# Moving the gate-column transposes and their evacuation from the shared scratch bank to a projection accumulator, one unit later

A Trainium2 kernel in raw Bass, reviewed for correctness before it was run.

## The reference

~~~python
import jax
import jax.numpy as jnp
from jax import lax
import numpy as np
D_MODEL = 1024
BATCH = 1
SEQ = 256
DEPTH = 1
D_MIX = 2 * D_MODEL
EPS = 1e-6
NEG_INF = -1e30
ATT_WIDTH = D_MIX // 4
ATT_HEAD_DIM = 64
ATT_HEADS = ATT_WIDTH // ATT_HEAD_DIM
MOBA_BLOCK = 256
MOBA_TOPK = 3
MOBA_Q_CHUNK = 32
SSM_WIDTH = D_MIX // 2
SSM_HEAD_DIM = 64
SSM_HEADS = SSM_WIDTH // SSM_HEAD_DIM
SSM_GROUPS = 2
SSM_STATE = 128
SSM_CONV = 4
SSM_CHUNK = 128
SSM_CONV_DIM = SSM_WIDTH + 2 * SSM_GROUPS * SSM_STATE
MLSTM_WIDTH = D_MIX // 4
MLSTM_HEAD_DIM = 128
MLSTM_HEADS = MLSTM_WIDTH // MLSTM_HEAD_DIM
MLSTM_CONV = 4
MLSTM_CHUNK = 128
FFN_HIDDEN = 11 * D_MODEL // 4
FFN_CONV = 3
PROJ_SIZES = (ATT_WIDTH, ATT_WIDTH, ATT_WIDTH,
              SSM_WIDTH, SSM_CONV_DIM, SSM_HEADS,
              2 * MLSTM_WIDTH, MLSTM_WIDTH, MLSTM_WIDTH,
              MLSTM_HEADS, MLSTM_HEADS)
P_IN = sum(PROJ_SIZES)
kernel_name = "hybrid_moba_ssd_mlstm_convglu"
def rmsnorm(x, w):
    xf = x.astype(jnp.float32)
    y = xf * lax.rsqrt(jnp.mean(xf * xf, axis=-1, keepdims=True) + EPS)
    return (y * w.astype(jnp.float32)).astype(x.dtype)
def causal_dwconv(x, w, b):
    k_width, chans = w.shape
    y = lax.conv_general_dilated(x, w[:, None, :].astype(x.dtype), window_strides=(1,),
                                 padding=[(k_width - 1, 0)],
                                 dimension_numbers=('NWC', 'WIO', 'NWC'),
                                 feature_group_count=chans)
    return y + b.astype(x.dtype)
def split_columns(t, sizes):
    offs = np.cumsum(np.array(sizes))[:-1]
    return jnp.split(t, [int(o) for o in offs], axis=-1)
def moba_attention(q, k, v):
    bsz, seq, heads, dh = q.shape
    n_blocks = -(-seq // MOBA_BLOCK)
    n_gate = max(n_blocks, MOBA_TOPK)
    pad = n_blocks * MOBA_BLOCK - seq
    q = q.transpose(0, 2, 1, 3)
    k = jnp.pad(k.transpose(0, 2, 1, 3), ((0, 0), (0, 0), (0, pad), (0, 0)))
    v = jnp.pad(v.transpose(0, 2, 1, 3), ((0, 0), (0, 0), (0, pad), (0, 0)))
    k_blocks = k.reshape(bsz, heads, n_blocks, MOBA_BLOCK, dh)
    v_blocks = v.reshape(bsz, heads, n_blocks, MOBA_BLOCK, dh)
    k_mean = jnp.mean(k_blocks.astype(jnp.float32), axis=3)
    k_mean = jnp.pad(k_mean, ((0, 0), (0, 0), (0, n_gate - n_blocks), (0, 0)))
    n_chunks = seq // MOBA_Q_CHUNK
    q_chunks = jnp.moveaxis(q.reshape(bsz, heads, n_chunks, MOBA_Q_CHUNK, dh), 2, 0)
    b_idx = jnp.arange(bsz)[:, None, None, None]
    h_idx = jnp.arange(heads)[None, :, None, None]
    slot = jnp.arange(MOBA_TOPK + 1)
    is_routed = slot < MOBA_TOPK
    key_off = jnp.arange(MOBA_BLOCK)
    block_ids = jnp.arange(n_gate)
    scale = dh ** -0.5
    def attend_chunk(args):
        qc, c = args
        start = c * MOBA_Q_CHUNK
        own = start // MOBA_BLOCK
        q_pos = start + jnp.arange(MOBA_Q_CHUNK)
        gate = jnp.einsum('bhqd,bhnd->bhqn', qc.astype(jnp.float32), k_mean)
        gate = jnp.where(block_ids < own, gate, NEG_INF)
        _, top_idx = lax.top_k(gate, MOBA_TOPK)
        top_idx = jnp.minimum(top_idx, n_blocks - 1)
        own_idx = jnp.full(top_idx.shape[:-1] + (1,), own, dtype=top_idx.dtype)
        sel = jnp.concatenate([top_idx, own_idx], axis=-1)
        k_sel = k_blocks[b_idx, h_idx, sel]
        v_sel = v_blocks[b_idx, h_idx, sel]
        s = jnp.einsum('bhqd,bhqrkd->bhqrk', qc, k_sel,
                       preferred_element_type=jnp.float32) * scale
        causal = (own * MOBA_BLOCK + key_off)[None, :] <= q_pos[:, None]
        valid = jnp.where(is_routed[None, :, None], (slot < own)[None, :, None],
                          causal[:, None, :])
        p = jax.nn.softmax(jnp.where(valid, s, NEG_INF), axis=(-2, -1))
        return jnp.einsum('bhqrk,bhqrkd->bhqd', p.astype(v_sel.dtype), v_sel)
    out = lax.map(attend_chunk, (q_chunks, jnp.arange(n_chunks)))
    return out.transpose(1, 0, 3, 2, 4).reshape(bsz, seq, heads * dh)
def mamba2_ssd(z, xbc, dt_raw, conv_w, conv_b, dt_bias, a_log, d_skip, norm_w):
    bsz, seq, _ = z.shape
    hpg = SSM_HEADS // SSM_GROUPS
    n_chunks = seq // SSM_CHUNK
    xbc = jax.nn.silu(causal_dwconv(xbc, conv_w, conv_b)).astype(jnp.float32)
    xs, b_in, c_in = jnp.split(xbc, [SSM_WIDTH, SSM_WIDTH + SSM_GROUPS * SSM_STATE], axis=-1)
    xs = xs.reshape(bsz, n_chunks, SSM_CHUNK, SSM_GROUPS, hpg, SSM_HEAD_DIM)
    b_in = b_in.reshape(bsz, n_chunks, SSM_CHUNK, SSM_GROUPS, SSM_STATE)
    c_in = c_in.reshape(bsz, n_chunks, SSM_CHUNK, SSM_GROUPS, SSM_STATE)
    dt = jax.nn.softplus(dt_raw.astype(jnp.float32) + dt_bias.astype(jnp.float32))
    dt = dt.reshape(bsz, n_chunks, SSM_CHUNK, SSM_GROUPS, hpg)
    a = -jnp.exp(a_log.astype(jnp.float32)).reshape(SSM_GROUPS, hpg)
    log_decay = jnp.cumsum(dt * a, axis=2)
    x_dt = xs * dt[..., None]
    causal = jnp.tril(jnp.ones((SSM_CHUNK, SSM_CHUNK), dtype=bool))[:, :, None, None]
    seg = log_decay[:, :, :, None] - log_decay[:, :, None, :]
    decay = jnp.exp(jnp.where(causal, seg, -jnp.inf))
    cb = jnp.einsum('bclgn,bcsgn->bclsg', c_in, b_in)
    y = jnp.einsum('bclsg,bclsge,bcsgep->bclgep', cb, decay, x_dt)
    to_end = jnp.exp(log_decay[:, :, -1:] - log_decay)
    chunk_states = jnp.einsum('bclgn,bclge,bclgep->bcgepn', b_in, to_end, x_dt)
    chunk_decay = jnp.exp(log_decay[:, :, -1])
    def carry_state(state, inp):
        s_chunk, d_chunk = inp
        return state * d_chunk[..., None, None] + s_chunk, state
    init = jnp.zeros((bsz, SSM_GROUPS, hpg, SSM_HEAD_DIM, SSM_STATE), jnp.float32)
    _, start = lax.scan(carry_state, init,
                        (jnp.moveaxis(chunk_states, 1, 0), jnp.moveaxis(chunk_decay, 1, 0)))
    start = jnp.moveaxis(start, 0, 1)
    y = y + jnp.einsum('bclgn,bcgepn,bclge->bclgep', c_in, start, jnp.exp(log_decay))
    y = y + xs * d_skip.astype(jnp.float32).reshape(SSM_GROUPS, hpg)[:, :, None]
    y = y.reshape(bsz, seq, SSM_WIDTH) * jax.nn.silu(z.astype(jnp.float32))
    y = rmsnorm(y.reshape(bsz, seq, SSM_GROUPS, SSM_WIDTH // SSM_GROUPS),
                norm_w.reshape(SSM_GROUPS, SSM_WIDTH // SSM_GROUPS))
    return y.reshape(bsz, seq, SSM_WIDTH).astype(z.dtype)
def mlstm_chunkwise(qk_pre, v, o_pre, i_pre, f_pre, conv_w, conv_b, i_bias, f_bias, norm_w):
    out_dtype = o_pre.dtype
    bsz, seq, _ = v.shape
    n_chunks = seq // MLSTM_CHUNK
    shp = (bsz, n_chunks, MLSTM_CHUNK, MLSTM_HEADS, MLSTM_HEAD_DIM)
    gshp = shp[:-1]
    qk = jax.nn.silu(causal_dwconv(qk_pre, conv_w, conv_b)).astype(jnp.float32)
    q, k = jnp.split(qk, 2, axis=-1)
    q = q.reshape(shp)
    k = k.reshape(shp) * (MLSTM_HEAD_DIM ** -0.5)
    v = v.astype(jnp.float32).reshape(shp)
    log_i = (i_pre.astype(jnp.float32) + i_bias.astype(jnp.float32)).reshape(gshp)
    log_f = jax.nn.log_sigmoid(f_pre.astype(jnp.float32) + f_bias.astype(jnp.float32)).reshape(gshp)
    cum_f = jnp.cumsum(log_f, axis=2)
    tot_f = cum_f[:, :, -1]
    a = tot_f[:, :, None] - cum_f + log_i
    m_loc = jnp.max(a, axis=2)
    w_loc = jnp.exp(a - m_loc[:, :, None])
    c_loc = jnp.einsum('bclh,bclhd,bclhe->bchde', w_loc, v, k)
    n_loc = jnp.einsum('bclh,bclhe->bche', w_loc, k)
    def carry_state(carry, inp):
        c_st, n_st, m_st = carry
        cl, nl, ml, gc = inp
        m_new = jnp.maximum(gc + m_st, ml)
        s_old = jnp.exp(gc + m_st - m_new)
        s_new = jnp.exp(ml - m_new)
        new = (c_st * s_old[..., None, None] + cl * s_new[..., None, None],
               n_st * s_old[..., None] + nl * s_new[..., None],
               m_new)
        return new, carry
    init = (jnp.zeros((bsz, MLSTM_HEADS, MLSTM_HEAD_DIM, MLSTM_HEAD_DIM), jnp.float32),
            jnp.zeros((bsz, MLSTM_HEADS, MLSTM_HEAD_DIM), jnp.float32),
            jnp.zeros((bsz, MLSTM_HEADS), jnp.float32))
    _, (c_start, n_start, m_start) = lax.scan(
        carry_state, init,
        (jnp.moveaxis(c_loc, 1, 0), jnp.moveaxis(n_loc, 1, 0),
         jnp.moveaxis(m_loc, 1, 0), jnp.moveaxis(tot_f, 1, 0)))
    c_start = jnp.moveaxis(c_start, 0, 1)
    n_start = jnp.moveaxis(n_start, 0, 1)
    m_start = jnp.moveaxis(m_start, 0, 1)
    causal = jnp.tril(jnp.ones((MLSTM_CHUNK, MLSTM_CHUNK), dtype=bool))[:, :, None]
    d = cum_f[:, :, :, None] - cum_f[:, :, None, :] + log_i[:, :, None, :]
    d = jnp.where(causal, d, -jnp.inf)
    inter = cum_f + m_start[:, :, None]
    m_row = jnp.maximum(jnp.max(d, axis=3), inter)
    w_intra = jnp.exp(d - m_row[:, :, :, None])
    w_inter = jnp.exp(inter - m_row)
    scores = jnp.einsum('bcthd,bcshd->bctsh', q, k) * w_intra
    num = (jnp.einsum('bctsh,bcshd->bcthd', scores, v)
           + w_inter[..., None] * jnp.einsum('bchde,bcthe->bcthd', c_start, q))
    den = jnp.sum(scores, axis=3) + w_inter * jnp.einsum('bche,bcthe->bcth', n_start, q)
    h = num / jnp.maximum(jnp.abs(den), jnp.exp(-m_row))[..., None]
    h = rmsnorm(h, norm_w.reshape(MLSTM_HEADS, MLSTM_HEAD_DIM))
    h = jax.nn.sigmoid(o_pre.astype(jnp.float32)).reshape(shp) * h
    return h.reshape(bsz, seq, MLSTM_WIDTH).astype(out_dtype)
def conv_glu(h, w_up, conv_w, conv_b, w_down):
    gate, val = jnp.split(jnp.einsum('bsd,df->bsf', h, w_up), 2, axis=-1)
    gate = causal_dwconv(gate, conv_w, conv_b)
    return jnp.einsum('bsf,fd->bsd', jax.nn.gelu(gate, approximate=False) * val, w_down)
def setup_inputs(seed: int = 0) -> dict:
    key = jax.random.key(seed)
    ks = jax.random.split(key, 24)
    f32 = jnp.float32
    def nrm(k, shape, scale):
        return jax.random.normal(k, shape, f32) * scale
    def gain(k, shape):
        return 1.0 + 0.02 * jax.random.normal(k, shape, f32)
    dt0 = jnp.exp(jax.random.uniform(ks[7], (DEPTH, SSM_HEADS), f32,
                                     minval=float(np.log(1e-3)), maxval=float(np.log(1e-1))))
    return {
        "x": jax.random.normal(ks[0], (BATCH, SEQ, D_MODEL), f32),
        "norm1_w": gain(ks[1], (DEPTH, D_MODEL)),
        "w_in": nrm(ks[2], (DEPTH, D_MODEL, P_IN), D_MODEL ** -0.5),
        "q_norm_w": gain(ks[3], (DEPTH, ATT_HEAD_DIM)),
        "k_norm_w": gain(ks[4], (DEPTH, ATT_HEAD_DIM)),
        "ssm_conv_w": nrm(ks[5], (DEPTH, SSM_CONV, SSM_CONV_DIM), SSM_CONV ** -0.5),
        "ssm_conv_b": nrm(ks[6], (DEPTH, SSM_CONV_DIM), 0.02),
        "ssm_dt_bias": dt0 + jnp.log(-jnp.expm1(-dt0)),
        "ssm_a_log": jnp.log(jax.random.uniform(ks[8], (DEPTH, SSM_HEADS), f32, minval=1.0, maxval=16.0)),
        "ssm_d": gain(ks[9], (DEPTH, SSM_HEADS)),
        "ssm_norm_w": gain(ks[10], (DEPTH, SSM_WIDTH)),
        "mlstm_conv_w": nrm(ks[11], (DEPTH, MLSTM_CONV, 2 * MLSTM_WIDTH), MLSTM_CONV ** -0.5),
        "mlstm_conv_b": nrm(ks[12], (DEPTH, 2 * MLSTM_WIDTH), 0.02),
        "mlstm_i_bias": nrm(ks[13], (DEPTH, MLSTM_HEADS), 0.1),
        "mlstm_f_bias": jnp.linspace(3.0, 6.0, MLSTM_HEADS, dtype=f32)[None, :]
                        + nrm(ks[14], (DEPTH, MLSTM_HEADS), 0.02),
        "mlstm_norm_w": gain(ks[15], (DEPTH, MLSTM_WIDTH)),
        "w_out": nrm(ks[16], (DEPTH, D_MIX, D_MODEL), D_MIX ** -0.5),
        "norm2_w": gain(ks[17], (DEPTH, D_MODEL)),
        "ffn_w_up": nrm(ks[18], (DEPTH, D_MODEL, 2 * FFN_HIDDEN), D_MODEL ** -0.5),
        "ffn_conv_w": nrm(ks[19], (DEPTH, FFN_CONV, FFN_HIDDEN), FFN_CONV ** -0.5),
        "ffn_conv_b": nrm(ks[20], (DEPTH, FFN_HIDDEN), 0.02),
        "ffn_w_down": nrm(ks[21], (DEPTH, FFN_HIDDEN, D_MODEL), FFN_HIDDEN ** -0.5),
    }
def reference(x, norm1_w, w_in, q_norm_w, k_norm_w, ssm_conv_w, ssm_conv_b, ssm_dt_bias,
              ssm_a_log, ssm_d, ssm_norm_w, mlstm_conv_w, mlstm_conv_b, mlstm_i_bias,
              mlstm_f_bias, mlstm_norm_w, w_out, norm2_w, ffn_w_up, ffn_conv_w, ffn_conv_b,
              ffn_w_down):
    bsz, seq, _ = x.shape
    for l in range(DEPTH):
        h = rmsnorm(x, norm1_w[l])
        proj = jnp.einsum('bsd,dp->bsp', h, w_in[l])
        (aq, ak, av, z, xbc, dt_raw, m_qk, m_v, m_o, m_i, m_f) = split_columns(proj, PROJ_SIZES)
        head_shape = (bsz, seq, ATT_HEADS, ATT_HEAD_DIM)
        aq = rmsnorm(aq.reshape(head_shape), q_norm_w[l])
        ak = rmsnorm(ak.reshape(head_shape), k_norm_w[l])
        y_att = moba_attention(aq, ak, av.reshape(head_shape))
        y_ssm = mamba2_ssd(z, xbc, dt_raw, ssm_conv_w[l], ssm_conv_b[l], ssm_dt_bias[l],
                           ssm_a_log[l], ssm_d[l], ssm_norm_w[l])
        y_mlstm = mlstm_chunkwise(m_qk, m_v, m_o, m_i, m_f, mlstm_conv_w[l], mlstm_conv_b[l],
                                  mlstm_i_bias[l], mlstm_f_bias[l], mlstm_norm_w[l])
        mix = jnp.concatenate([y_att, y_ssm, y_mlstm], axis=-1)
        x = x + jnp.einsum('bsm,md->bsd', mix, w_out[l])
        h = rmsnorm(x, norm2_w[l])
        x = x + conv_glu(h, ffn_w_up[l], ffn_conv_w[l], ffn_conv_b[l], ffn_w_down[l])
    return x
_drawn_inputs = setup_inputs
def setup_inputs(seed=0):
    import zlib
    import numpy as np
    out = dict(_drawn_inputs(seed))
    spreads = {}
    factors = {'q_norm_w': 8.0,
     'k_norm_w': 8.0,
     'ssm_conv_b': 2.985,
     'ssm_d': 5.652,
     'ssm_norm_w': 4.766,
     'mlstm_conv_b': 8.0,
     'mlstm_i_bias': 8.0,
     'mlstm_norm_w': 8.0,
     'norm2_w': 4.333,
     'ffn_conv_b': 6.151}
    for name, (base, spread) in spreads.items():
        noise = np.random.default_rng([zlib.crc32(name.encode()), seed]).standard_normal(out[name].shape)
        drawn = base * np.exp(spread * noise) if base else spread * noise
        out[name] = jnp.asarray(drawn.astype(out[name].dtype))
    for name, factor in factors.items():
        out[name] = (out[name] * factor).astype(out[name].dtype)
    return out
~~~

## The kernel before

This version passed the check below.

Parts that the change does not touch are left out, as marked.

~~~python
from contextlib import ExitStack
import concourse.bass as bass
from concourse import mybir
F32 = mybir.dt.float32
F32R = mybir.dt.float32r
ACT = mybir.ActivationFunctionType
ALU = mybir.AluOpType
AX = mybir.AxisListType
P = 128
EPS = 1e-6
NEG = -1e30
def columns(D, SH):
    AW, SW = D // 2, D
    MW = D // 2
    o_z = 3 * AW
    o_xbc = o_z + SW
    o_dt = o_xbc + SW + 4 * P
    o_mqk = o_dt + SH
    o_mv = o_mqk + 2 * MW
    o_mo = o_mv + MW
    o_if = o_mo + MW
    GC = 512
    groups = [o_xbc, o_xbc + GC, o_xbc + 2 * GC, o_mqk, o_mqk + GC, o_mv, 0, AW, o_mo, 2 * AW, o_z, o_z + GC]
    return groups, o_dt, o_if
OUT_PAIRS = [0, 12, 14, 2, 4, 6, 8, 10]
def build(nc, A, out):
    _, T, D = A["x"].shape
    NT = T // P
    KD = D // P
    AW, DH = D // 2, 64
    AH = AW // DH
    SW = D
    SH, NG = SW // 64, 2
    MW = D // 2
    MH = MW // P
    FH = A["w_down"].shape[0] * 2
    FC = FH // P
    FJ = FC // 2
    GC = 512
    SCALE_A = DH ** -0.5
    SCALE_M = float(P) ** -0.5
    VA = 132
    assert (T, D, SH, AH, MH) == (256, 1024, 16, 8, 4) and FC % 2 == 0 and FJ % 2 == 1
    GROUPS, _, _ = columns(D, SH)
    NCONV = 5
    G_MV, G_AQ, G_AK, G_MO, G_AV, G_Z = 5, 6, 7, 8, 9, 10
    U_Z = 2 * G_Z
    U_OUT = 2 * len(GROUPS)
    U_FFN = U_OUT + len(OUT_PAIRS)
    POOL_UNITS = (3, 4, 5, 6, 7, 8, 9, 10, 12, U_FFN + 1)
    NR = 3
    with ExitStack() as ctx:
        def sb(name, shape, dt=F32):
            return ctx.enter_context(nc.sbuf_tensor(name, shape, dt))
        def sem(name):
            return ctx.enter_context(nc.semaphore(name))
# ... lines 57 to 109 left out
        EL = xw_b[:, 0:1024].rearrange("p (c l) -> p c l", c=KD)
# ... lines 111 to 127 left out
        pj = [ctx.enter_context(nc.psum_tensor(f"pj{i}", [P, 1024], F32)) for i in range(2)]
        mx = [ctx.enter_context(nc.psum_tensor(f"mx{i}", [P, 1024], F32)) for i in range(2)]
# ... lines 130 to 139 left out
        C_DT, C_LD, C_DTE = (0, 16), (32, 48), 80
        C_G, C_ENM, C_WI = (96, 100), (104, 108), 112
# ... lines 142 to 161 left out
        ld_rows = nc.dram_tensor("ld_rows", [1, SH * T], F32)
        m_rows_d = nc.dram_tensor("m_rows_d", [1, MH * T], F32)
# ... lines 164 to 194 left out
        TAIL = [(0, 0, 512), (0, 512, 512), (1, 0, 512), (1, 512, 256), (1, 768, 256)]
# ... lines 196 to 280 left out
        NCONST = 9
        @block.gpsimd
        def _(pool):
# ... lines 284 to 301 left out
            pool.wait_ge(s.root_inv, 1)
            nc.gpsimd.tensor_scalar(rdiag[:, 0, :], ident[:, :], stat[:, 2:3], None, ALU.mult).then_inc(s.diag0, 1)
            pool.wait_ge(s.w0_in0, 16)
            pool.tensor_copy(whi[:, 0, 0:512], wraw[:, 0, 0:512]).then_inc(s.w0_first, 1)
# ... lines 306 to 331 left out
        def _(act):
            def split(u, slot=None, count=None):
                if slot is None:
                    slot, count = u % NR, landed(u)
# ... lines 336 to 338 left out
                nc.scalar.copy(whi[:, slot, :], wraw[:, slot, :]).then_inc(s.hi_done, 1)
            def row_norm(ready, ssq, ms, rt, col, between=None):
                for t in range(NT):
                    if t and between:
                        split(between)
                    act.wait_ge(*ready[t])
                    nc.scalar.activation(junk, x_sb[:, t, :], ACT.Square,
                                         accum_out=stat[:, col + t:col + t + 1]).then_inc(ssq, 1)
                    act.wait_ge(ms, t + 1)
                    r = stat[:, col + 2 + t:col + 3 + t]
                    nc.scalar.activation(r, r, ACT.Sqrt).then_inc(rt, 1)
            def transposed_hi(ps_sem, hi_sem, dst, pcol, banks, only=None):
                for b in range(banks) if only is None else [only]:
                    act.wait_ge(ps_sem, b + 1)
# ... lines 353 to 376 left out
            def conv_act(g, b):
                act.wait_ge(s.conv_done, 2 * g + b + 1)
                c = (g - 3 if g >= 3 else g) * 4 + 2 * b
                nc.scalar.activation((mqkT if g >= 3 else xbcT)[:, c:c + 2, :], acc[:, b, :, :], ACT.Silu).then_inc(s.conv_act, 1)
# ... lines 381 to 393 left out
            def w_exp():
                act.wait_ge(s.mb_spread, 16)
                act.wait_ge(s.cols_ready, 3)
                for h in range(MH):
                    for c in range(NT):
                        nc.scalar.activation(Wm[:, h, c, :], Wm[:, h, c, :], ACT.Exp, scale=-1.0,
                                             bias=cols[:, C_G[c] + h:C_G[c] + h + 1]).then_inc(s.w_exp, 1)
            def bc_copy():
                act.wait_ge(s.bc_ps, 2)
# ... lines 403 to 410 left out
            def seg_exp(j):
                act.wait_ge((s.ldb_even, s.ldb_odd)[j % 2], 16 * (j // 2 + 1))
                for c in range(NT):
                    for h in range(4):
                        nc.scalar.activation(seg[:, j % 2, c, h, :], seg[:, j % 2, c, h, :], ACT.Exp,
                                             bias=cols[:, C_LD[c] + 4 * j + h:C_LD[c] + 4 * j + h + 1]).then_inc(s.seg_exp, 1)
            def mv_copy():
                group_computed(G_MV)
                nc.scalar.copy(vaug[:, :, :, 0:P],
                               pj[G_MV % 2][:, :].rearrange("p (c h d) -> p c h d", c=NT, h=MH)).then_inc(s.mv_ready, 1)
            def cst_copy():
                act.wait_ge(s.cst_ps, 1)
# ... lines 423 to 426 left out
            def qk_square(g):
                group_computed(g)
                nc.scalar.activation(qk_rows[:, g - G_AQ, :], pj[g % 2][:, :], ACT.Square).then_inc(s.qk_sq, 1)
            def qk_root(i):
                act.wait_ge(s.qk_ms, i + 1)
# ... lines 432 to 437 left out
            def av_copy():
                group_computed(G_AV)
                nc.scalar.copy(v_att, pj[G_AV % 2][:, :].rearrange("p (c n) -> p c n", c=NT)).then_inc(s.av_ready, 1)
            def mo_evac():
                group_computed(G_MO)
                nc.scalar.activation(so, pj[G_MO % 2][:, :].rearrange("p (c n) -> p c n", c=NT), ACT.Sigmoid).then_inc(s.mo_ready, 1)
            def z_table():
                nc.scalar.preload_act_table(ACT.Silu)
# ... lines 446 to 664 left out
        def _(dve):
# ... lines 666 to 674 left out
            def heads(ap, k):
                return ap.unsqueeze(2).to_broadcast([P, ap.shape[1], k])
            def split(u, slot=None):
                if isinstance(u, int) and u in POOL_UNITS:
                    return
                if slot is None:
                    slot = u % NR
                dve.wait_ge(s.hi_done, hi_count(u))
                nc.vector.tensor_tensor(wlo[:, slot, :], wraw[:, slot, :], whi[:, slot, :].bitcast(F32),
                                        ALU.subtract).then_inc(s.lo_done, 1)
            def row_norm(ssq, ms, rt, rows, col, before=None):
                for t in range(NT):
                    if before:
                        before(t)
                    r = stat[:, col + 2 + t:col + 3 + t]
                    dve.wait_ge(ssq, t + 1)
                    nc.vector.tensor_scalar(r, stat[:, col + t:col + t + 1], 1.0 / D, EPS, ALU.mult, ALU.add).then_inc(ms, 1)
                    dve.wait_ge(rt, t + 1)
                    link(nc.vector.reciprocal(r, r))
                    nc.vector.tensor_scalar(xn[:, t, :], x_sb[:, t, :], r, None, ALU.mult).then_inc(rows, 1)
            def transposed_lo(hi_sem, lo_sem, dst_hi, dst_lo, pcol, banks, only=None):
                for b in range(banks) if only is None else [only]:
                    dve.wait_ge(hi_sem, 2 * b + 2)
                    for i in range(2):
# ... lines 699 to 702 left out
            def rows_softplus():
                dve.wait_ge(s.small_ps, 1)
                mark(nc.vector.tensor_scalar(r_u[:, 0, :], bank[0][0:16, 0:T], bias3[0:16, 0:1], None, ALU.add))
                link(nc.vector.tensor_scalar(r_u[:, 1, :], bank[0][32:48, 0:T], -1.0, None, ALU.mult))
                mark(nc.vector.tensor_scalar(r_u[0:4, 1, :], r_u[0:4, 1, :], bias3[0:4, 1:2], None, ALU.subtract))
                link(nc.vector.tensor_scalar(r_li, bank[0][64:68, 0:T], bias3[64:68, 2:3], None, ALU.add))
                nc.vector.scalar_tensor_tensor(out=r_e, in0=r_u, scalar=-1.0, in1=r_u, op0=ALU.mult, op1=ALU.max).then_inc(s.rows_abs, 1)
                dve.wait_ge(s.rows_e, 1)
                nc.vector.tensor_scalar(r_v, r_e, 1.0, None, ALU.add).then_inc(s.rows_v, 1)
                dve.wait_ge(s.rows_v, 1)
                link(nc.vector.scalar_tensor_tensor(out=r_e, in0=r_v, scalar=1.0, in1=r_e, op0=ALU.subtract, op1=ALU.subtract))
                dve.wait_ge(s.rows_l, 1)
                link(nc.vector.tensor_tensor(r_l, r_l, r_e, ALU.subtract))
                link(nc.vector.scalar_tensor_tensor(out=r_u, in0=r_u, scalar=0.0, in1=r_l, op0=ALU.max, op1=ALU.add))
            def rows_scans():
                dve.wait_ge(s.expa_r, 1)
                link(nc.vector.tensor_scalar(r_dta, r_u[:, 0, :], expa[:, 0:1], -1.0, ALU.mult, ALU.mult))
                for c in range(NT):
                    q = slice(c * P, (c + 1) * P)
                    mark(nc.vector.tensor_tensor_scan(ld[:, q], ones[0:16, :], r_dta[:, q], 0.0, ALU.mult, ALU.add))
                    mark(nc.vector.tensor_tensor_scan(r_cumf[:, q], ones[0:4, :], r_u[0:4, 1, q], 0.0, ALU.mult, ALU.subtract))
                settled()
                link(nc.vector.tensor_tensor(r_g, r_li, r_cumf, ALU.subtract))
                link(nc.vector.tensor_tensor_scan(mrow[:, 0:P], ones[0:4, :], r_g[:, 0:P], 0.0, ALU.mult, ALU.max))
                link(nc.vector.tensor_tensor(mstart[:, :], r_cumf[:, P - 1:P], mrow[:, P - 1:P], ALU.add))
                link(nc.vector.tensor_tensor_scan(mrow[:, P:T], ones[0:4, :], r_g[:, P:T], mstart[:, 0:1], ALU.mult, ALU.max))
                nc.vector.tensor_tensor(r_enm, r_cumf, mrow[:, :], ALU.add).then_inc(s.rows_mx, 1)
            def rows_dec():
                dve.wait_ge(s.rows_ex, 3)
                nc.vector.tensor_tensor(r_dec[:, 0:P], r_dec[:, 0:P], r_u[:, 0, 0:P], ALU.mult).then_inc(s.rows_sc, 1)
            def cols_copy():
                dve.wait_ge(s.cols_ps, 1)
                nc.vector.tensor_scalar(cols[:, C_LD[0]:C_LD[1] + 16], bank[0][:, C_LD[0]:C_LD[1] + 16], -1.0, None, ALU.mult).then_inc(s.cols_ready, 1)
                nc.vector.tensor_copy(cols[:, 0:C_LD[0]], bank[0][:, 0:C_LD[0]]).then_inc(s.cols_ready, 1)
                nc.vector.tensor_copy(cols[:, C_DTE:116], bank[0][:, C_DTE:116]).then_inc(s.cols_ready, 1)
            def conv_sum(u):
                dve.wait_ge(s.conv_low, u - 1)
                hi = part_of(conv_home(u), 0)
                nc.vector.tensor_tensor(hi, hi, conv_half(u), ALU.add).then_inc(s.conv_sum, 1)
            def conv_taps(g, b):
                dve.wait_ge(s.conv_base, 4 * g + 2 * b + 2)
                for back in (1, 2, 3):
                    for i in range(2):
                        c = (g - 3 if g >= 3 else g) * 4 + 2 * b + i
                        w = (p_mcw + 8 * (3 - back) if g >= 3 else p_scw + 12 * (3 - back)) + c
                        ins = nc.vector.scalar_tensor_tensor(out=acc[:, b, i, back:T], in0=conv_block(g, b, i)[:, 0:T - back],
                                                             scalar=par[:, w:w + 1], in1=acc[:, b, i, back:T],
                                                             op0=ALU.mult, op1=ALU.add)
                        if back == 3 and i == 1:
                            ins.then_inc(s.conv_done, 1)
                        else:
                            mark(ins)
                    if back < 3:
                        settled()
            def xs_evac(c, half):
                dve.wait_ge(s.xs_ps, 2 * c + half + 1)
                ps = bank[half].rearrange("p (h d) -> p h d", h=8)
                cs = slice(half * GC, (half + 1) * GC)
                def of(ap):
                    return ap.rearrange("p (h d) -> p h d", h=8)
                if c == 0:
                    nc.vector.tensor_tensor(of(xw_b[:, cs]), ps, heads(cols[:, C_DTE + 8 * half:C_DTE + 8 * half + 8], 64), ALU.mult)
                d = C_DT[c] + 8 * half
                nc.vector.tensor_tensor(of(xdt[:, c, cs]), ps, heads(cols[:, d:d + 8], 64), ALU.mult).then_inc(s.xs_done, 1)
            def skip(g):
                dve.wait_ge(s.conv_act, 2 * g + 2)
                for c in range(4 * g, 4 * g + 4):
                    mark(nc.vector.tensor_scalar(yT[:, c, :], xbcT[:, c, :], par[:, p_D + c:p_D + c + 1], None, ALU.mult))
            def inter_evac():
                dve.wait_ge(s.inter_ps, 1)
# ... lines 773 to 802 left out
            def int1_evac():
                dve.wait_ge(s.int1_ps, 1)
                wi = cols[:, C_WI:C_WI + 4].rearrange("p (b h) -> p b h", b=2).unsqueeze(3).to_broadcast([P, 2, 2, P + 1])
                nc.vector.tensor_tensor(four_of(nu[:, 1, :, :]), four, wi, ALU.mult).then_inc(s.int1_done, 1)
            def nu1_evac():
# ... lines 808 to 811 left out
            def m_rows(c):
# ... lines 813 to 815 left out
                link(nc.vector.scalar_tensor_tensor(out=den, in0=raw, scalar=-1.0, in1=raw, op0=ALU.mult, op1=ALU.max))
                link(nc.vector.tensor_tensor(den, den, cols[:, C_ENM[c]:C_ENM[c] + 4], ALU.max))
                link(nc.vector.reciprocal(den, den))
                nv = nu[:, c, :, 0:P]
# ... lines 820 to 838 left out
            def qk_scale(i):
# ... lines 840 to 842 left out
                nc.vector.tensor_tensor(qk_rows[:, i, :].rearrange("p (a d) -> p a d", d=DH),
                                        pj[(G_AQ + i) % 2][:, :].rearrange("p (a d) -> p a d", d=DH), heads(r, DH),
                                        ALU.mult).then_inc(s.qk_rows, 1)
            def p_mask(h):
# ... lines 847 to 854 left out
                link(nc.vector.tensor_reduce(sums[:, h, 1:2], p[:, P:384], AX.X, ALU.max))
                nc.vector.tensor_scalar(sums[:, h, 2:4], sums[:, h, 0:2], -SCALE_A, None, ALU.mult).then_inc(s.p_masked, 1)
            def p_scale(h):
                dve.wait_ge(s.p_exp, 2 * h + 2)
                link(nc.vector.reciprocal(sums[:, h, 6:8], sums[:, h, 4:6]))
                for t, (a, b) in enumerate(((0, P), (P, 384))):
                    p = pr[h % 5][:, a:b]
                    nc.vector.tensor_scalar(p, p, sums[:, h, 6 + t:7 + t], None, ALU.mult).then_inc(s.p_scaled, 1)
            def att_lo(r):
                dve.wait_ge(s.att_hi, r + 1)
# ... lines 865 to 891 left out
            def add_att():
                dve.wait_ge(s.unit_done, U_OUT + 4)
                for t in range(NT):
                    nc.vector.tensor_tensor(x_sb[:, t, :], x_sb[:, t, :], pj[t][:, :], ALU.add).then_inc(s.x2_att, 1)
            def add_ssm():
                dve.wait_ge(s.unit_done, U_OUT + 6)
                dve.wait_ge(s.yg_r, 1)
                for t in range(NT):
                    dve.wait_ge(s.x2_att, t + 1)
                    nc.vector.scalar_tensor_tensor(out=x_sb[:, t, :], in0=mx[t][:, :], scalar=stat[:, 20 + 2 * t:21 + 2 * t],
                                                   in1=x_sb[:, t, :], op0=ALU.mult, op1=ALU.add).then_inc(s.x2_g0, 1)
            jobs, first_jobs = {}, {}
            def at(slot, job, *args):
                jobs.setdefault(slot, []).append((job, args))
            def first_at(slot, job, *args):
                first_jobs.setdefault(slot, []).append((job, args))
            at(0, rows_softplus)
            at(2, conv_taps, 0, 0)
            first_at(3, conv_sum, 2)
            at(3, conv_taps, 0, 1)
            at(3, conv_taps, 1, 0)
            first_at(4, conv_sum, 3)
            at(4, rows_scans)
            at(4, conv_taps, 1, 1)
            first_at(5, conv_sum, 4)
            at(5, rows_dec)
            at(5, conv_taps, 2, 0)
            first_at(6, conv_sum, 5)
            at(6, cols_copy)
            at(6, conv_taps, 2, 1)
            first_at(7, conv_sum, 6)
            at(7, xs_evac, 0, 0)
            at(7, xs_evac, 0, 1)
            at(7, conv_taps, 3, 0)
            at(7, skip, 0)
            first_at(8, conv_sum, 7)
            at(8, conv_taps, 3, 1)
            first_at(9, conv_sum, 8)
            first_at(9, xs_evac, 1, 0)
            first_at(9, xs_evac, 1, 1)
            at(9, conv_taps, 4, 0)
            at(9, skip, 1)
            first_at(10, conv_sum, 9)
            at(10, conv_taps, 4, 1)
            at(12, inter_evac)
            for j in range(4):
                if j == 2:
                    at(16, sw_evac, 1)
                if j == 1:
                    first_at(13, mt, 1)
                else:
                    at((12, None, 16, 18)[j], mt, j)
                if j < 2:
                    at(14, y_add, j)
                else:
                    first_at(20, y_add, j)
            at(14, ktok_evac)
            at(14, sw_evac, 0)
            for i in range(2):
# ... lines 951 to 1015 left out
            dve.wait_ge(s.root_inv, 2)
            nc.vector.tensor_scalar(rdiag[:, 1, :], ident[:, :], stat[:, 3:4], None, ALU.mult).then_inc(s.diag1, 1)
            piece_lo(0, 0)
            h_lo(0)
            nc.vector.tensor_scalar(xn[:, 1, right], x_sb[:, 1, right], stat[:, 3:4], None, ALU.mult).then_inc(s.xn_second, 1)
            for k in (1, 2, 3):
                piece_lo(0, k)
# ... lines 1023 to 1034 left out
            def add_mix(half, t):
# ... lines 1036 to 1040 left out
                dve.wait_ge(s.x2_g0, t + 1)
                nc.vector.scalar_tensor_tensor(out=x_sb[:, t, cs], in0=pj[t][:, cs], scalar=stat[:, 21 + 2 * t:22 + 2 * t],
                                               in1=x_sb[:, t, cs], op0=ALU.mult, op1=ALU.add).then_inc(s.x2_ready, 1)
            def x2_lo(half):
# ... lines 1045 to 1052 left out
            def x2_root():
# ... lines 1054 to 1056 left out
                for t in range(NT):
                    nc.vector.tensor_scalar(rdiag[:, t, :], ident[:, :], stat[:, 38 + t:39 + t], None, ALU.mult).then_inc(s.rdiag_ready, 1)
            add_mix(0, 0)
            add_mix(0, 1)
# ... lines 1061 to 1118 left out
            for k in range(2):
# ... lines 1120 to 1135 left out
                nc.vector.tensor_tensor(gT_lo[:, b, k, :], glu[:, k, :], gT_hi[:, b, k, :].bitcast(F32), ALU.subtract).then_inc(s.glo, 1)
            def add_out(src, k):
                t, at, n = TAIL[k]
                rows = x_sb[:, t, at:at + n]
                return nc.vector.scalar_tensor_tensor(out=rows, in0=src, scalar=stat[:, 38 + t:39 + t], in1=rows, op0=ALU.mult, op1=ALU.add)
            dve.wait_ge(s.unit_done, U_FFN + 3 * FJ - 1)
            nc.vector.scalar_tensor_tensor(out=x_sb[:, 1, 512:1024], in0=mx[1][:, 512:1024], scalar=stat[:, 39:40], in1=x_sb[:, 1, 512:1024],
# ... lines 1143 to 1149 left out
        def _(pe):
            def products(ps, a_hi, a_lo, b_hi, b_lo, start, stop, shared=False):
# ... lines 1152 to 1154 left out
                return pe_mm(ps, a_lo, b_hi, start=False, stop=stop, skip_group_check=shared)
            def channels_first(ps, slot, half, turned=None, pieces=None, between=None):
                for k in range(4):
                    kk = half * 4 + k
# ... lines 1159 to 1169 left out
            def tokens_first(ps, slot, half):
# ... lines 1171 to 1177 left out
                return ins
            def pairs(home, slot, ks, turned=None):
                for k in ks:
                    if turned:
# ... lines 1182 to 1190 left out
                return ins
            def rows_times_pair(dst, a_hi, a_lo, slot, first, last, ready=None, z_read=False, ffn=False):
                for k in range(2):
                    if ready:
# ... lines 1195 to 1203 left out
                return ins
            def transpose(dst, src, k=P):
                return nc.tensor.transpose(dst, src, ident[0:k, 0:k])
            def mm(dst, a, b, start=True, stop=True):
                return nc.tensor.matmul(dst, a, b, start=start, stop=stop)
# ... lines 1209 to 1237 left out
                    if k == 0:
                        pe.wait_ge(s.w0_first, 1)
                    else:
                        pe.wait_ge(s.w0_hi, k)
                    for c in range(4):
                        nc.tensor.matmul(ps[:, c * T:(c + 1) * T], whi[:, 0, k * 512 + c * P:k * 512 + (c + 1) * P], hT_hi[:, k, :],
                                         start=k == 0 and c % 2 == 0, stop=False, skip_group_check=True)
                    pe.wait_ge(s.w0_lo, k + 1)
                    for c in range(4):
                        nc.tensor.matmul(ps[:, c * T:(c + 1) * T], wlo[:, 0, k * 512 + c * P:k * 512 + (c + 1) * P], hT_hi[:, k, :],
                                         start=False, stop=False, skip_group_check=True)
                    pe.wait_ge(s.lo_T, k + 1)
                    for c in range(4):
                        ins = nc.tensor.matmul(ps[:, c * T:(c + 1) * T], whi[:, 0, k * 512 + c * P:k * 512 + (c + 1) * P], hT_lo[:, k, :],
                                               start=False, stop=False, skip_group_check=True)
                return ins
            def small_proj():
                pe.wait_ge(s.w24_lo, 1)
                pe.wait_ge(s.lo_T, 5)
                for k in range(KD):
                    pe.wait_ge(s.lo_T, k + 1)
                    ins = products(bank[0][0:68, 0:T], w24hi[:, k, :], w24lo[:, k, :],
                                   hT_hi[:, k, :], hT_lo[:, k, :], k == 0, k == KD - 1)
                ins.then_inc(s.small_ps, 1)
            def cols_turn():
                pe.wait_ge(s.rows_sc, 1)
                pe.wait_ge(s.rows_ex, 3)
                lo, hi = slice(0, P), slice(P, T)
                for col, src in ((C_DT[0], r_u[:, 0, lo]), (C_DT[1], r_u[:, 0, hi]), (C_LD[0], ld[:, lo]), (C_LD[1], ld[:, hi]),
                                 (C_DTE, r_dec[:, lo])):
                    transpose(bank[0][:, col:col + 16], src, 16)
                for col, src in ((C_G[0], r_g[:, lo]), (C_G[1], r_g[:, hi]), (C_ENM[0], r_enm[:, lo]), (C_ENM[1], r_enm[:, hi]),
                                 (C_WI, r_wi[:, hi])):
                    ins = transpose(bank[0][:, col:col + 4], src, 4)
                ins.then_inc(s.cols_ps, 1)
            def xs_turn(c):
                if c == 0:
                    pe.wait_ge(s.conv_act, 4)
                    pe.wait_ge(s.cols_ready, 3)
                else:
                    pe.wait_ge(s.xs_done, 2)
                for half in range(2):
                    for i in range(4):
                        ins = transpose(bank[half][:, i * P:(i + 1) * P], xbcT[:, 4 * half + i, c * P:(c + 1) * P])
                    ins.then_inc(s.xs_ps, 1)
            def bc():
                pe.wait_ge(s.conv_act, 6)
                pe.wait_ge(s.xs_done, 4)
                for g in range(NG):
                    for c in range(NT):
                        q = slice(c * P, (c + 1) * P)
                        k = 2 * g + c
                        ins = mm(bank[0][:, k * P:(k + 1) * P], xbcT[:, 8 + g, q], xbcT[:, 10 + g, q])
                ins.then_inc(s.bc_ps, 1)
                for g in range(NG):
                    ins = transpose(bank[1][:, g * P:(g + 1) * P], xbcT[:, 8 + g, 0:P])
                ins.then_inc(s.bc_ps, 1)
            def state():
                pe.wait_ge(s.bc_copied, 2)
                pe.wait_ge(s.conv_done, 9)
                mm(bank[2], btok[:, 0, :], xw_b[:, 0:GC])
                mm(bank[3][:, 0:3 * P], btok[:, 1, :], xw_b[:, GC:GC + 3 * P])
                mm(bank[3][:, 3 * P:GC], btok[:, 1, :], xw_b[:, GC + 3 * P:2 * GC]).then_inc(s.st_ps, 1)
            def inter():
                pe.wait_ge(s.st_copied, 1)
                for g in range(NG):
# ... lines 1304 to 1382 left out
            def o_out(h):
                pe.wait_ge(s.pT_copied, h + 1)
                pe.wait_ge(s.av_ready, 1)
                if h >= 2:
                    pe.wait_ge(s.att_lo, h // 2)
                o = bank[3][64 * (h % 2):64 * (h % 2) + 64, :]
                mm(o[:, 0:T], v_att[:, 0, 64 * h:64 * h + 64], pT[:, h % 4, 0:T], True, False)
                mm(o[:, P:T], v_att[:, 1, 64 * h:64 * h + 64], pT[:, h % 4, T:384], False, True).then_inc(s.o_ps, 1)
            def ml_turn():
                pe.wait_ge(s.ml_rows, NT)
                pe.wait_ge(s.p_masked, AH)
                for b in range(2):
                    for i in range(2):
                        for c in range(NT):
                            ins = transpose(bank[b][:, i * T + c * P:i * T + (c + 1) * P], nu[:, c, 2 * b + i, 0:P])
                    ins.then_inc(s.mlT_ps, 1)
            def y_ssq():
                pe.wait_ge(s.yg_sum, NG)
                pe.wait_ge(s.mlT_lo, MH)
                for t in range(NT):
                    for g in range(NG):
                        ins = mm(bank[0][:, 2 * t + g:2 * t + g + 1], szT[:, 4 * g, t * P:(t + 1) * P], ones[:, 0:1])
                ins.then_inc(s.yg_ssq, 1)
            jobs = {}
            def at(slot, job, *args):
                jobs.setdefault(slot, []).append((job, args))
            at(0, small_proj)
            at(5, cols_turn)
            at(6, xs_turn, 0)
            at(8, xs_turn, 1)
            at(9, bc)
            at(10, state)
            at(11, inter)
            at(13, y_out, 0)
            at(13, y_out, 1)
            at(13, kt)
            at(13, scores, 0)
            at(15, cst)
            at(15, scores, 1)
            at(16, num0)
            at(16, qk_turn, 0)
            at(17, qk_turn, 1)
            at(17, int1)
            at(18, num1)
            at(19, y_out, 2)
            at(19, y_out, 3)
            for r in range(2):
                at(18 + r, s_out, 2 * r)
                at(18 + r, s_out, 2 * r + 1)
            for r in range(5):
                if r < 4:
                    at(21 + r, pT_out, 2 * r)
                if r == 0:
                    at(21, s_out, 4)
                    at(21, s_out, 5)
                if r > 0:
                    at(26 if r == 4 else 21 + r, o_out, 2 * r - 2)
                    at(26 if r == 4 else 21 + r, o_out, 2 * r - 1)
                if r == 1:
                    at(22, s_out, 6)
                    at(22, s_out, 7)
                if r < 4:
                    at(21 + r, pT_out, 2 * r + 1)
            at(23, ml_turn)
            at(26, y_ssq)
            pe.wait_ge(s.consts, 1)
            for _ in range(12):
                mm(bank[3][:, 0:P], ones[:, :], ones[:, :])
            pe.wait_ge(s.consts, 4)
            turn_first()
            read_by = [(s.conv_done, 2 * g + 2) for g in range(NCONV)] + [
                (s.mv_ready, 1), (s.qk_rows, 1), (s.qk_rows, 2), (s.mo_ready, 1), (s.av_ready, 1)]
            freed = {4: 1, 5: 2, 6: 3, 7: 5, 8: 6, 9: 4}
            for u in range(U_OUT):
                g, half = divmod(u, 2)
                if u >= U_Z + NT:
                    pe.wait_ge(s.z_sum, u - U_Z - 1)
                elif u >= U_Z:
                    pe.wait_ge(*read_by[G_Z - NT + u - U_Z])
                elif u in freed:
                    pe.wait_ge(s.conv_done, freed[u] + 1)
                elif half == 0 and g >= NCONV:
                    pe.wait_ge(*read_by[g - 2])
                if u >= 2:
                    lo_ready(pe, u)
                if u == 0:
                    first_unit(pj[0]).then_inc(s.unit_done, 1)
                elif u == 1:
                    channels_first(pj[0], u, half, s.lo_T, s.w1_lo).then_inc(s.unit_done, 1)
                elif u < 2 * NCONV:
                    pairs(conv_home(u), u % NR, range(KD)).then_inc(s.unit_done, 1)
                elif u >= U_Z:
                    pairs(pj[u % 2], u % NR, range(KD)).then_inc(s.unit_done, 1)
                else:
                    tokens_first(pj[g % 2], u % NR, half).then_inc(s.unit_done, 1)
                for job, args in jobs.get(u, []):
                    job(*args)
            def mix(kc):
                if 4 <= kc < 12:
                    return hT_hi[:, kc - 4, :], hT_lo[:, kc - 4, :]
                c = kc if kc < 4 else kc - 8
                return mixT_hi[:, c, :], mixT_lo[:, c, :]
            def mix_ready(kc):
                if kc < 4:
                    pe.wait_ge(s.att_lo, kc + 1)
                elif kc < 12:
                    pe.wait_ge(s.ssmT_lo, kc - 4 + 1)
                else:
                    pe.wait_ge(s.mlT_lo, kc - 12 + 1)
            for i, kc in enumerate(OUT_PAIRS[:-1]):
# ... lines 1493 to 1498 left out
                if i == 6:
                    pe.wait_ge(s.x2_att, NT)
                rows_times_pair(mx if 4 <= i < 6 else pj, [a for a, _ in parts], [b for _, b in parts], u % NR, i in (0, 4, 6), i in (3, 5),
                                lambda k: mix_ready(kc + k), i == 0).then_inc(s.unit_done, 1)
                for job, args in jobs.get(u, []):
                    job(*args)
            def last_pair(half, t):
                kc, u = OUT_PAIRS[-1], U_FFN - 1
                for k in range(2):
                    a_hi, a_lo = mix(kc + k)
                    w = slice(k * 1024 + half * 512, k * 1024 + (half + 1) * 512)
                    ins = products(pj[t][:, half * 512:(half + 1) * 512], a_hi[:, t * P:(t + 1) * P], a_lo[:, t * P:(t + 1) * P],
                                   whi[:, u % NR, w], wlo[:, u % NR, w], False, k == 1)
                return ins
# ... lines 1513 to 1540 left out
            first, rest = range(KD // 2), range(KD // 2, KD)
            pairs(pj[0], U_FFN % NR, first, s.h2_lo)
            x2_turn(1)
            spread_r()
            lo_ready(pe, U_FFN + 1)
            pairs(pj[1], (U_FFN + 1) % NR, first)
            pairs(pj[0], U_FFN % NR, rest, s.h2_lo).then_inc(s.unit_done, 1)
            pairs(pj[1], (U_FFN + 1) % NR, rest).then_inc(s.unit_done, 1)
            def step(i, b, first=False, last=False):
                for h in range(2):
                    pe.wait_ge(s.summed, i * 2 + (h + 1))
                    lo_ready(pe, step_unit(i, h))
                    pairs(pj[h], step_slot(h), range(KD)).then_inc(s.unit_done, 1)
                down(i, b, step_slot(2), step_unit(i, 2), first=first, last=last)
            ffn_steps(pe, step)
# ... lines 1556 to 1572 left out
def laid_out(inputs):
    import numpy as np
    x = np.ascontiguousarray(inputs["x"])
    D = x.shape[2]
    KD = D // P
    SH = inputs["ssm_d"].shape[1]
# ... lines 1579 to 1581 left out
    FH = w_down.shape[0]
    FC = FH // P
# ... lines 1584 to 1590 left out
    par = np.zeros((P, P + 4 * FC + 2 + 4 + KD), np.float32)
    col = 0
    for name in ("norm1_w", "norm2_w", "ssm_conv_w", "ssm_conv_b", "mlstm_conv_w", "mlstm_conv_b", "mlstm_norm_w", "ssm_norm_w",
                 "ffn_conv_w", "ffn_conv_b"):
        v = np.asarray(inputs[name]).reshape(-1, P)
        par[:, col:col + v.shape[0]] = v.transpose(1, 0)
        col += v.shape[0]
    for name in ("q_norm_w", "k_norm_w"):
        v = np.asarray(inputs[name])[0]
        par[0:64, col], par[64:128, col] = v, v
        col += 1
    for i, (name, r) in enumerate((("ssm_dt_bias", 0), ("mlstm_f_bias", 0), ("mlstm_i_bias", 64), ("ssm_a_log", 0))):
# ... lines 1603 to 1622 left out
def kernel(**inputs):
# ... lines 1624 to 1629 left out
    for name, laid in laid_out(inputs).items():
        a = _np.ascontiguousarray(laid)
        arrays[f"in_{name}"] = a
        args[name] = nc.dram_tensor(f"in_{name}", a.shape, _mybir.dt.from_np(a.dtype), kind="ExternalInput").ap()
    shape = inputs["x"].shape
    result = nc.dram_tensor("out_x", shape, _mybir.dt.from_np(_np.dtype("float32")), kind="ExternalOutput").ap()
# ... lines 1636 to 1639 left out
~~~

## The change

The per-token gate columns (dt, log decay, decay to end and the mLSTM gates) were transposed into `bank[0]`, the bank that the x transposes need next, so `xs_turn(0)` had to wait for their evacuation. The change puts these transposes into `pj[0]`, which is idle between convolution unit 4 and unit 9. `cols_turn` moves to slot 6 and waits until unit 4 has been consumed, and unit 9 waits for the evacuation before it overwrites the accumulator. `xs_turn(0)` can then follow `cols_turn` on the tensor engine without waiting for the vector engine's copies.

~~~diff
--- before.py
+++ after.py
@@ -731,11 +731,11 @@
                 dve.wait_ge(s.rows_ex, 3)
                 nc.vector.tensor_tensor(r_dec[:, 0:P], r_dec[:, 0:P], r_u[:, 0, 0:P], ALU.mult).then_inc(s.rows_sc, 1)
             def cols_copy():
                 dve.wait_ge(s.cols_ps, 1)
-                nc.vector.tensor_scalar(cols[:, C_LD[0]:C_LD[1] + 16], bank[0][:, C_LD[0]:C_LD[1] + 16], -1.0, None, ALU.mult).then_inc(s.cols_ready, 1)
-                nc.vector.tensor_copy(cols[:, 0:C_LD[0]], bank[0][:, 0:C_LD[0]]).then_inc(s.cols_ready, 1)
-                nc.vector.tensor_copy(cols[:, C_DTE:116], bank[0][:, C_DTE:116]).then_inc(s.cols_ready, 1)
+                nc.vector.tensor_scalar(cols[:, C_LD[0]:C_LD[1] + 16], pj[0][:, C_LD[0]:C_LD[1] + 16], -1.0, None, ALU.mult).then_inc(s.cols_ready, 1)
+                nc.vector.tensor_copy(cols[:, 0:C_LD[0]], pj[0][:, 0:C_LD[0]]).then_inc(s.cols_ready, 1)
+                nc.vector.tensor_copy(cols[:, C_DTE:116], pj[0][:, C_DTE:116]).then_inc(s.cols_ready, 1)
             def conv_sum(u):
                 dve.wait_ge(s.conv_low, u - 1)
                 hi = part_of(conv_home(u), 0)
                 nc.vector.tensor_tensor(hi, hi, conv_half(u), ALU.add).then_inc(s.conv_sum, 1)
@@ -916,11 +916,11 @@
             first_at(5, conv_sum, 4)
             at(5, rows_dec)
             at(5, conv_taps, 2, 0)
             first_at(6, conv_sum, 5)
-            at(6, cols_copy)
             at(6, conv_taps, 2, 1)
             first_at(7, conv_sum, 6)
+            at(7, cols_copy)
             at(7, xs_evac, 0, 0)
             at(7, xs_evac, 0, 1)
             at(7, conv_taps, 3, 0)
             at(7, skip, 0)
@@ -1261,20 +1261,20 @@
                 ins.then_inc(s.small_ps, 1)
             def cols_turn():
                 pe.wait_ge(s.rows_sc, 1)
                 pe.wait_ge(s.rows_ex, 3)
+                pe.wait_ge(s.conv_done, 5)
                 lo, hi = slice(0, P), slice(P, T)
                 for col, src in ((C_DT[0], r_u[:, 0, lo]), (C_DT[1], r_u[:, 0, hi]), (C_LD[0], ld[:, lo]), (C_LD[1], ld[:, hi]),
                                  (C_DTE, r_dec[:, lo])):
-                    transpose(bank[0][:, col:col + 16], src, 16)
+                    transpose(pj[0][:, col:col + 16], src, 16)
                 for col, src in ((C_G[0], r_g[:, lo]), (C_G[1], r_g[:, hi]), (C_ENM[0], r_enm[:, lo]), (C_ENM[1], r_enm[:, hi]),
                                  (C_WI, r_wi[:, hi])):
-                    ins = transpose(bank[0][:, col:col + 4], src, 4)
+                    ins = transpose(pj[0][:, col:col + 4], src, 4)
                 ins.then_inc(s.cols_ps, 1)
             def xs_turn(c):
                 if c == 0:
                     pe.wait_ge(s.conv_act, 4)
-                    pe.wait_ge(s.cols_ready, 3)
                 else:
                     pe.wait_ge(s.xs_done, 2)
                 for half in range(2):
                     for i in range(4):
@@ -1406,9 +1406,9 @@
             jobs = {}
             def at(slot, job, *args):
                 jobs.setdefault(slot, []).append((job, args))
             at(0, small_proj)
-            at(5, cols_turn)
+            at(6, cols_turn)
             at(6, xs_turn, 0)
             at(8, xs_turn, 1)
             at(9, bc)
             at(10, state)
@@ -1460,8 +1460,10 @@
                 elif u >= U_Z:
                     pe.wait_ge(*read_by[G_Z - NT + u - U_Z])
                 elif u in freed:
                     pe.wait_ge(s.conv_done, freed[u] + 1)
+                    if u == 9:
+                        pe.wait_ge(s.cols_ready, 3)
                 elif half == 0 and g >= NCONV:
                     pe.wait_ge(*read_by[g - 2])
                 if u >= 2:
                     lo_ready(pe, u)
~~~

## The check

The check is the build for the chip, then a run in the instruction-level simulator with its race detector on. The run must end, and the outputs must be finite and agree with the reference within bounds. The ways it can end:

A. it passes
B. a data race: two accesses to the same memory (SBUF, PSUM or DRAM) that nothing orders, a PSUM bank conflict among them
C. a semaphore race: a wait that different increments can meet, or an increment or clear that is not ordered with a wait and can change what the wait sees
D. deadlock or hang: instructions wait on each other for ever, whether the build finds the cycle, the simulator stops, or the run times out
E. NaN or inf turns up in an output or on the way
F. wrong values: finite, but they differ from the reference by more than the check allows
G. a read of memory that was never written or still holds another tile's data, or an access out of bounds
H. the build refuses the kernel: no space, an operand or instruction that the hardware rules do not allow, or a check of the builder such as low-precision accumulation
I. the chip stops the program with an error

## The review, before the run

**Is `pj[0]` free when the transposes write it?**
- Units 0 and 1 write `pj[0]`. The table `freed = {4: 1, 5: 2, 6: 3, 7: 5, 8: 6, 9: 4}` then gives the chain of homes 0/1→4→9, 2→5→7 and 3→6→8.
- Unit 10 (`G_MV`, `pj[1]`) waits for `conv_done` 8, so 2→5→7 is `pj[1]`. `state` waits for 9 before writing banks 2 and 3, so 3→6→8 lies there. That leaves 4 and 9 on `pj[0]`.
- `conv_done` rises once per `conv_taps`, in order (0,0),(0,1),(1,0),(1,1),(2,0). The value 5 means unit 4 is consumed, so `pe.wait_ge(s.conv_done, 5)` is right. The scalar engine's reads of unit 4 precede it through `conv_low` and `conv_base`.

**Reuse of `pj[0]`.** Unit 9 waits for `cols_ready` 3, and `cols_copy` makes exactly three increments. Units 7 and 8 use other homes. No bank conflict appears.

**`bank[0]` between `small_proj` and `xs_turn(0)`.** `rows_softplus` reads the bank. `cols_turn` still waits for `rows_sc` first on the same PE stream, so `xs_turn(0)` comes after those reads. Safe.

**Columns.** The ranges 0:32, 32:64 and 80:116 are all written by the transposes before they are copied, and all lie in one 2 KiB bank. Safe.

**Progress.** PE slot 6 needs DVE slot 5. DVE slot 7 first needs unit 6, which PE finishes before its slot 6 jobs, so PE and DVE do not form a cycle. `w_exp` on the scalar engine waits for `cols_ready` 3. Its slot is not shown, and it would be trouble only if it came before the unit 6 low copy.

**Who orders `cols` inside the vector engine? This is the place that deserves least trust.**
- `cols_copy` writes `cols[:, C_DTE:116]` and `cols[:, 0:C_LD[0]]` with only `.then_inc(s.cols_ready, 1)`. It has no `link` and no wait on `cols_ready`.
- The next job in the same slot is now `xs_evac(0, 0)`. Its `xw_b` product reads `cols[:, 80:88]` and its `xdt` product reads `cols[:, 0:8]`. `xs_evac(0, 1)` reads 88:96 and 8:16.
- Its only wait is `dve.wait_ge(s.xs_ps, 2 * c + half + 1)`.
- Before the change, that wait also covered `cols`: `xs_turn(0)` held `pe.wait_ge(s.cols_ready, 3)`, so `xs_ps` ≥ 1 implied that all three copies had completed.
- The change deletes that line. `xs_turn(0)` now waits only for `conv_act` 4, so `xs_ps` can reach 1 and 2 before any copy has run. The new wait for `cols_ready` stands before unit 9, too late to help.
- `conv_taps(2, 1)`, which used to stand between the copies and `xs_evac`, now runs before them.

Program order on the vector engine does not settle this. The Trainium skill's page "VectorE: DVE Perf Modes" says the drain between two vector ops does not make a same-engine read after write safe without a semaphore. The kernel follows that rule elsewhere. `add_ssm` waits for its own engine's `x2_att`, `rows_softplus` waits for its own `rows_v`, `conv_taps` calls `settled()` between taps, and `row_norm` links `reciprocal`. The read of columns 80:88 directly follows the instruction that writes 80:116, and no semaphore path joins them. The race detector should report this pair. A `dve.wait_ge(s.cols_ready, 3)` at the end of `cols_copy` would close it.

**Numerics.** The arithmetic is unchanged, so an in-order execution would give the old values. What is missing is the ordering.

Chances: A 7%, B 84%, C 1%, D 4%, E 1%, F 1%, G 1%, H 1%, I 0%.

Forecast: B

## The result

The version failed with a data race.

~~~text
RaceCondition: Single-core race (core 0)
READ(cols) without proper synchronization with prior op WRITE(cols) which is DVE instruction #87, but this READ is only synchronized with DVE instructions through #81.
Prior Instruction I-1044 : DVE TensorCopy out=[dt.float32@cols_set+80:[[116, 128], [1, 36]]] in=[dt.float32@pj0_set+80:[[1024, 128], [1, 36]]]  update:S[cols_ready]++1
Current Instruction I-1046 : DVE TensorTensor wait:S[xs_ps]>=1 out=[dt.float32@xw_b_set:[[1056, 128], [1, 512]]] in=[dt.float32@mx0_set:[[1024, 128], [1, 512]], dt.float32@cols_set+80:[[116, 128], [1, 8], [0, 64]]] op=AluOpType.mult 
~~~

## The repair

A later version passed the same check. Against the failing version:

~~~diff
--- before.py
+++ after.py
@@ -749,18 +749,19 @@
                                                              scalar=par[:, w:w + 1], in1=acc[:, b, i, back:T],
                                                              op0=ALU.mult, op1=ALU.add)
                         if back == 3 and i == 1:
                             ins.then_inc(s.conv_done, 1)
                         else:
                             mark(ins)
                     if back < 3:
                         settled()
             def xs_evac(c, half):
+                dve.wait_ge(s.cols_ready, 3)
                 dve.wait_ge(s.xs_ps, 2 * c + half + 1)
                 ps = bank[half].rearrange("p (h d) -> p h d", h=8)
                 cs = slice(half * GC, (half + 1) * GC)
                 def of(ap):
                     return ap.rearrange("p (h d) -> p h d", h=8)
                 if c == 0:
                     nc.vector.tensor_tensor(of(xw_b[:, cs]), ps, heads(cols[:, C_DTE + 8 * half:C_DTE + 8 * half + 8], 64), ALU.mult)
                 d = C_DT[c] + 8 * half
                 nc.vector.tensor_tensor(of(xdt[:, c, cs]), ps, heads(cols[:, d:d + 8], 64), ALU.mult).then_inc(s.xs_done, 1)
~~~

## Why

**The fault.** `cols_copy` fills `cols` with three vector instructions. Each carries only `.then_inc(s.cols_ready, 1)`. The next job in vector slot 7 is `xs_evac(0, 0)`, which reads `cols` and in the failing version has one wait of its own: `dve.wait_ge(s.xs_ps, 2 * c + half + 1)`. Nothing on the vector engine waited for `cols_ready` before that read.

**How it was ordered before.** The order ran through the tensor engine. The copies raised `cols_ready`. `xs_turn(0)` held `pe.wait_ge(s.cols_ready, 3)`, then ran its transposes and raised `xs_ps`. The vector engine's wait on `xs_ps` therefore implied that all three copies had completed. That wait protected two things: `bank[0]` against being overwritten before it was read, and `cols` against being read before it was written.

**What the change removed.** Moving the column transposes to `pj[0]` ended the first need, because `xs_turn(0)` no longer overwrites what `cols_copy` reads. The change deleted the wait, and with it the second protection. `xs_turn(0)` now waits only for `conv_act` 4, so `xs_ps` can reach 1 before any copy has run. The added `pe.wait_ge(s.cols_ready, 3)` for `u == 9` comes after the slot 6 jobs in tensor-engine order. It guards the reuse of `pj[0]` and cannot pass its knowledge to the earlier `xs_ps`.

**The message, piece by piece.**
- The prior write takes 36 columns from `cols_set+80` out of `pj0_set+80`. This is the third copy, `cols[:, C_DTE:116]`, since 116 − 80 = 36.
- The current read is `wait:S[xs_ps]>=1`, with output `xw_b_set` and input `cols_set+80` as eight columns broadcast 64 times. With `c` = 0 and `half` = 0 the wait value is 1 and the columns are 80:88, so it is the `xw_b` product of `xs_evac(0, 0)`.
- The write is DVE instruction #87, and what the read had waited for reaches only through #81. Program order on the vector engine does not count as synchronisation for the checker.

**The repair.** It is one line, `dve.wait_ge(s.cols_ready, 3)` at the head of `xs_evac`. Three is the full number of increments, so the wait can be met only once all three copies have completed. It covers the reported read and also the `xdt` products, which for `c` = 0 read `cols[:, 0:8]` and `cols[:, 8:16]` from the second copy.

It is a cure, because it places a completion wait between writer and reader. It cannot hang on its own engine, since `cols_copy` precedes it in slot 7. After `xs_evac(0, 0)` has passed it, the other three calls find it already met.

Nothing else of the change was altered. The move to `pj[0]`, the wait for `conv_done` 5, the new slots and the wait before unit 9 all stand in the version that passed, so the run does not fault them.

**Not settled.** The run stopped at the first race, so it does not show whether the `xdt` reads would have been reported too. Nor is it shown whether the wrong order would have changed any value.

## On a chip

It could do harm on a chip: the Trainium skill's page "VectorE: DVE Perf Modes" reports measured stale reads, in two patterns, when one vector op reads what the previous one just wrote with no semaphore between them. Neither pattern is exactly this one. A stale read here would put old contents of `cols` into `xw_b`. No chip run is shown, and the page also says one intervening vector op removed the effect, so how often it would strike this exact sequence is open.

## The review in hindsight

The review was right in both letter and place. The deciding step was to ask what the deleted line had been doing beyond its evident purpose: "`xs_turn(0)` held `pe.wait_ge(s.cols_ready, 3)`, so `xs_ps` ≥ 1 implied that all three copies had completed." It then looked at the waits that `xs_turn(0)` and unit 9 hold after the change and found that `conv_act` 4 does not cover the copies and that the new wait before unit 9 comes "too late to help". It named the pair the tool reported, the write of 80:116 and the read of 80:88.

Its proposed fix, the same wait at the end of `cols_copy`, differs from the repair only in place and was not run. Its findings that `pj[0]` is free and reused safely agree with the repaired version, which kept those lines and passed.

## What to carry to other kernels

When a wait is deleted because its buffer hazard is gone, list everything that reached later instructions through it, including data that went from one engine through another and back. A producer and consumer that follow each other on the vector engine still need a semaphore, a completed chain or an explicit drain between them: the checker demands it, and the skill's vector engine page reports stale reads without a semaphore. If the wait is moved to a later point, check whether anything still orders the consumer after that point.
